# A change to a kernel

A Trainium2 kernel in Tile. Each change is traced through the code before it is run; then its result is given, and at the end why.

## The inputs

From the reference program:

~~~python
D_MODEL = 1024
BATCH = 1
SEQ = 2048
DEPTH = 2
N_MIXERS = 2
N_ATTN_LAYERS = (DEPTH + 1) // 2
N_POOL_LAYERS = DEPTH // 2
N_HEADS = 16
QK_NOPE_DIM = 64
QK_ROPE_DIM = 32
V_HEAD_DIM = 64
Q_LORA_RANK = 256
KV_LORA_RANK = 128
ROPE_THETA = 10000.0
Q_BLOCK = 128
POOL_WINDOWS = (2, 4, 8, 16)
N_POOL_GROUPS = 4
POOL_GROUP_DIM = D_MODEL // N_POOL_GROUPS
N_EXPERT_GROUPS = 8
EXPERTS_PER_GROUP = 8
N_EXPERTS = N_EXPERT_GROUPS * EXPERTS_PER_GROUP
TOP_K_IN_GROUP = 2
D_EXPERT = 256
EXPERT_BLOCK = 128
DEEPNORM_ALPHA = (2 * DEPTH) ** 0.25
DEEPNORM_BETA = (8 * DEPTH) ** -0.25
LN_EPS = 1e-5
RMS_EPS = 1e-6
kernel_name = 'mla_pool_hier_moe_deepnorm'
_drawn_inputs = setup_inputs
def setup_inputs(seed: int = 0) -> dict:
    key = jax.random.key(seed)
    ks = jax.random.split(key, 24)
    f32 = jnp.float32
    nrm = lambda k, shape, s: jax.random.normal(k, shape, f32) * s
    LAT = Q_LORA_RANK + KV_LORA_RANK + QK_ROPE_DIM
    return {
        'x': jax.random.normal(ks[0], (BATCH, SEQ, D_MODEL), f32),
        'positions': (jnp.arange(SEQ, dtype=jnp.int32)[None, :]
                      + jax.random.randint(ks[1], (BATCH, 1), 0, 4096, dtype=jnp.int32)),
        'ln_g': 1.0 + nrm(ks[2], (DEPTH, 2, D_MODEL), 0.02),
        'ln_b': nrm(ks[3], (DEPTH, 2, D_MODEL), 0.02),
        'mla_w_in': nrm(ks[4], (N_ATTN_LAYERS, D_MODEL, LAT), D_MODEL ** -0.5),
        'mla_q_norm': 1.0 + nrm(ks[5], (N_ATTN_LAYERS, Q_LORA_RANK), 0.02),
        'mla_w_uq': nrm(ks[6], (N_ATTN_LAYERS, Q_LORA_RANK, N_HEADS * (QK_NOPE_DIM + QK_ROPE_DIM)), Q_LORA_RANK ** -0.5),
        'mla_kv_norm': 1.0 + nrm(ks[7], (N_ATTN_LAYERS, KV_LORA_RANK), 0.02),
        'mla_w_ukv': nrm(ks[8], (N_ATTN_LAYERS, KV_LORA_RANK, N_HEADS * (QK_NOPE_DIM + V_HEAD_DIM)), KV_LORA_RANK ** -0.5),
        'mla_w_o': nrm(ks[9], (N_ATTN_LAYERS, N_HEADS * V_HEAD_DIM, D_MODEL), (N_HEADS * V_HEAD_DIM) ** -0.5 * DEEPNORM_BETA),
        'pool_w': nrm(ks[10], (N_POOL_LAYERS, N_POOL_GROUPS, POOL_GROUP_DIM, POOL_GROUP_DIM), POOL_GROUP_DIM ** -0.5 * DEEPNORM_BETA),
        'pool_b': nrm(ks[11], (N_POOL_LAYERS, D_MODEL), 0.02),
        'pool_scale': 1.0 + nrm(ks[12], (N_POOL_LAYERS, D_MODEL), 0.1),
        'moe_w_grp': nrm(ks[13], (DEPTH, D_MODEL, N_EXPERT_GROUPS), D_MODEL ** -0.5),
        'moe_b_grp': nrm(ks[14], (DEPTH, N_EXPERT_GROUPS), 0.01),
        'moe_w_exp': nrm(ks[15], (DEPTH, D_MODEL, N_EXPERTS), D_MODEL ** -0.5),
        'moe_b_exp': nrm(ks[16], (DEPTH, N_EXPERTS), 0.01),
        'moe_w1': nrm(ks[17], (DEPTH, N_EXPERTS, D_MODEL, D_EXPERT), D_MODEL ** -0.5),
        'moe_w3': nrm(ks[18], (DEPTH, N_EXPERTS, D_MODEL, D_EXPERT), D_MODEL ** -0.5),
        'moe_w2': nrm(ks[19], (DEPTH, N_EXPERTS, D_EXPERT, D_MODEL), D_EXPERT ** -0.5 * DEEPNORM_BETA),
    }
def setup_inputs(seed=0):
    import zlib
    import numpy as np
    out = dict(_drawn_inputs(seed))
    spreads = {}
    factors = {'mla_q_norm': 8.0,
     'mla_kv_norm': 8.0,
     'pool_b': 3.723,
     'moe_b_grp': 7.327,
     'moe_b_exp': 26.989}
    for name, (base, spread) in spreads.items():
        noise = np.random.default_rng([zlib.crc32(name.encode()), seed]).standard_normal(out[name].shape)
        drawn = base * np.exp(spread * noise) if base else spread * noise
        out[name] = __import__('jax').numpy.asarray(drawn.astype(out[name].dtype))
    for name, factor in factors.items():
        out[name] = (out[name] * factor).astype(out[name].dtype)
    return out
~~~

## The kernel

This version passes the check below. Parts that the changes do not touch are left out, as marked.

~~~python
import math
from contextlib import ExitStack
import numpy as np
import concourse.bass as bass
import concourse.tile as tile
from concourse import mybir
F32 = mybir.dt.float32
F32R = mybir.dt.float32r
BF16 = mybir.dt.bfloat16
I32 = mybir.dt.int32
U32 = mybir.dt.uint32
AF = mybir.ActivationFunctionType
ALU = mybir.AluOpType
AX = mybir.AxisListType
PSUM = bass.MemoryType.PSUM
DRAM = bass.MemoryType.DRAM
P = 128
S = 2048
D = 1024
NT = S // P
ND = D // P
NE = 64
NP = NE // 2
HP = P // 2
NFLEX = 3
# ... lines 26 to 31 stand in the diff
NF = F // P
EMPTY = 1.0e6
H = 16
DN = 64
DR = 32
DV = 64
QL = 256
KL = 128
LAT = QL + KL + DR
DQ = DN + DR
TB = 512
NB = S // TB
SCALE = DQ ** -0.5
# ... lines 45 to 49 left out
class Consts:
    pass
def make_consts(tc, pool):
    nc = tc.nc
    c = Consts()
    c.ident = pool.tile([P, P], F32, name="ident")
    nc.gpsimd.memset(c.ident, 1.0)
    nc.gpsimd.affine_select(c.ident, c.ident, pattern=[[-1, P]], compare_op=ALU.is_equal, fill=0.0,
                            base=0, channel_multiplier=1)
    c.ones = pool.tile([P, P], F32, name="ones")
    nc.gpsimd.memset(c.ones, 1.0)
# ... lines 61 to 63 left out
    nc.gpsimd.affine_select(c.trib, c.onesb, pattern=[[1, P]], compare_op=ALU.is_gt, fill=0.0,
                            base=0, channel_multiplier=-1)
    c.triinc = pool.tile([P, P], F32, name="triinc")
    nc.gpsimd.affine_select(c.triinc, c.ones, pattern=[[1, P]], compare_op=ALU.is_ge, fill=0.0,
                            base=0, channel_multiplier=-1)
    c.fold = pool.tile([P, P], F32, name="fold")
    nc.gpsimd.affine_select(c.fold[:, 0:HP], c.ones[:, 0:HP], pattern=[[-1, HP]], compare_op=ALU.is_equal, fill=0.0,
                            base=0, channel_multiplier=1)
    nc.gpsimd.affine_select(c.fold[:, HP:], c.ones[:, HP:], pattern=[[1, HP]], compare_op=ALU.is_equal, fill=0.0,
                            base=HP + 1 - P - HP, channel_multiplier=1)
    c.iotai = pool.tile([P, P], I32, name="iotai")
    nc.gpsimd.iota(c.iotai, pattern=[[1, P]], base=0, channel_multiplier=0)
# ... lines 76 to 78 left out
    nc.gpsimd.iota(c.toki, pattern=[[P, NT]], base=1, channel_multiplier=1)
# ... lines 80 to 95 left out
    for _ in range(n):
        yield
def split(nc, hi, lo, src, lo_engine=None):
    nc.scalar.copy(hi, src)
    (lo_engine or nc.vector).tensor_tensor(lo, src, hi.bitcast(F32), op=ALU.subtract)
# ... lines 101 to 111 left out
def rope_tables(tc, pool, w, positions, invf, rsign):
    nc = tc.nc
    g, v = nc.gpsimd, nc.vector
    cos_all = pool.tile([P, S], F32, name="cos")
    sin_all = pool.tile([P, S], F32, name="sin")
    fr = pool.tile([P, 2], F32, name="fr")
    nc.scalar.dma_start(fr[:, 0:1], invf)
    nc.scalar.dma_start(fr[:, 1:2], rsign)
    def block(b):
        sl = slice(b * TB, (b + 1) * TB)
        cos, sin = cos_all[:, sl], sin_all[:, sl]
        pi = w.tile([P, TB], I32, name="posi", bufs=1)
        nc.scalar.dma_start(pi, positions[sl].partition_broadcast(P))
        ang = w.tile([P, TB], F32, name="ang", bufs=1)
        g.tensor_scalar(ang, pi, fr[:, 0:1], 0.0, op0=ALU.mult, op1=ALU.add)
        k = w.tile([P, TB], F32, name="turns", bufs=1)
        magic = 12582912.0
        g.tensor_scalar(k, ang, 1.0 / TWO_PI, magic, op0=ALU.mult, op1=ALU.add)
        g.tensor_scalar(k, k, -magic, 1.0, op0=ALU.add, op1=ALU.mult)
        yield
        c1 = 6.28125
        c2 = float(np.float32(round((TWO_PI - c1) * 2 ** 21) / 2 ** 21))
        c3 = TWO_PI - c1 - c2
        for cc in (c1, c2, c3):
            v.scalar_tensor_tensor(ang, k, -cc, ang, op0=ALU.mult, op1=ALU.add)
        yield
        v.tensor_scalar(k, ang, PI_LO, -PI_LO, op0=ALU.min, op1=ALU.max)
        v.tensor_scalar(cos, ang, math.pi / 2, None, op0=ALU.add)
        v.tensor_scalar(ang, cos, math.pi, -TWO_PI, op0=ALU.is_gt, op1=ALU.mult)
        g.tensor_tensor(ang, cos, ang, op=ALU.add)
        yield
        v.tensor_scalar(ang, ang, PI_LO, -PI_LO, op0=ALU.min, op1=ALU.max)
        yield
        nc.scalar.activation(sin, k, AF.Sin)
        nc.scalar.activation(cos, ang, AF.Sin)
        yield
# ... lines 148 to 161 stand in the diff
            nc.sync.dma_start(xr[t], I["xT"][:, t * P:t * P + 256].rearrange("(k p) t -> p k t", p=P))
        def wtiles(pool, shape, nm):
            return [pool.tile(shape, F32R, name=nm + s, bufs=1) for s in "HL"]
        def wsplit(wt, ap, lo_engine=None, width=1024):
            for i in range(wt[0].shape[1]):
                for j in range(0, wt[0].shape[2], width):
                    n = min(width, wt[0].shape[2] - j)
                    raw = pa.tile([P, 1024], F32, name="wraw", bufs=3)
                    nc.sync.dma_start(raw[:, :n], ap[i * P:(i + 1) * P, j:j + n])
                    yield
                    split(nc, wt[0][:, i, j:j + n], wt[1][:, i, j:j + n], raw[:, :n], lo_engine)
        win = wtiles(pa, [P, ND, LAT], "win")
        wuq = wtiles(p1, [P, QL // P, H * DQ], "wuq")
        wkv = wtiles(p1, [P, 1, H * (DN + DV)], "wkv")
# ... lines 176 to 182 stand in the diff
            if t % 2 == 0 and t not in xr:
                load_x(t)
            yield from wait_stages(4)
            xH = pa.tile([P, ND, P], F32R, name="xH")
            xL = pa.tile([P, ND, P], F32R, name="xL")
            src = xr[t - t % 2][:, :, (t % 2) * P:(t % 2 + 1) * P]
            for h in range(2):
                hs = slice(4 * h, 4 * h + 4)
                split(nc, xH[:, hs], xL[:, hs], src[:, hs])
                yield
            pl = psa.tile([P, LAT], F32, name="pl")
            for k in range(ND):
                for n, (a, w) in enumerate(((xH, win[0]), (xL, win[0]), (xH, win[1]))):
                    nc.tensor.matmul(pl, a[:, k, :], w[:, k, :], start=(k == 0 and n == 0), stop=(k == ND - 1 and n == 2))
                if k % 2:
                    yield
            sq = pa.tile([P, QL], F32, name="sq", bufs=1)
            ss = pa.tile([P, 2], F32, name="ss")
            nc.scalar.activation(sq, pl[:, 0:QL], AF.Square, accum_out=ss[:, 0:1])
            nc.scalar.activation(sq[:, 0:KL], pl[:, QL:QL + KL], AF.Square, accum_out=ss[:, 1:2])
            yield
            rs = pa.tile([P, 2], F32, name="rs")
            for i, n in enumerate((QL, KL)):
                nc.vector.tensor_scalar(rs[:, i:i + 1], ss[:, i:i + 1], 1.0 / n, RMS_EPS, op0=ALU.mult, op1=ALU.add)
                rsqrt(nc, pa, rs[:, i:i + 1])
            yield
            ln = pa.tile([P, LAT], F32, name="ln")
            nc.vector.tensor_scalar(ln[:, QL:QL + KL], pl[:, QL:QL + KL], rs[:, 1:2], None, op0=ALU.mult)
            nc.vector.tensor_copy(ln[:, QL + KL:], pl[:, QL + KL:])
            nc.scalar.activation(ln[:, 0:QL], pl[:, 0:QL], AF.Copy, scale=rs[:, 0:1])
            yield
            if tt == 0:
                cc[b] = (p2.tile([P, 3, TB], F32R, name="cH"), p2.tile([P, 3, TB], F32R, name="cL"),
                         p2.tile([DR, TB], F32, name="kr", bufs=1))
            cH, cL, kr = cc[b]
            pc = psa.tile([P, 4, P], F32, name="pc")
            for i in range(3):
                nc.tensor.transpose(pc[:, i, :], ln[:, i * P:(i + 1) * P], c.ident)
            nc.tensor.transpose(pc[:DR, 3, :], ln[:, QL + KL:], c.ident)
            yield
            sl = slice(tt * P, (tt + 1) * P)
            for i in range(3):
                nc.scalar.activation(cH[:, i, sl], pc[:, i, :], AF.Copy, scale=gq[:, i:i + 1])
# ... lines 226 to 230 left out
        def proj(b, col, w, ks, c0):
            cH, cL, kr = cc[b]
            pt = ps.tile([P, TB], F32, name="pt", bufs=4)
# ... lines 234 to 260 left out
        def key(b, tb, i):
            pt = proj(b, i, wkv, 1, 2)
            yield
            yield from halves(pt, K[:, 2 * i:2 * i + 2, :, tb].rearrange("s h d t -> (h d) s t"))
        def query(b, tb, i):
            pt = proj(b, i, wuq, 2, 0)
            yield
            yield from halves(pt, QN[:, 2 * i:2 * i + 2, :, tb].rearrange("s h d t -> (h d) s t"))
        def query_rope(b, tb, i):
            pt = proj(b, H // 2 + i, wuq, 2, 0)
            yield
            y = p2.tile([P, TB], F32, name="qy")
            yield from rope(y, pt, P, tb)
            yield from halves(y, QR[:, 4 * i:4 * i + 4, :, tb].rearrange("s h d t -> (h d) s t"))
        def value(b, tb, tt):
            cH, cL, kr = cc[b]
            v = p2.tile([P, H * DV], F32, name="v")
            sl = slice(tt * P, (tt + 1) * P)
            pvs = []
            for j in range(2):
                pv = ps.tile([P, TB], F32, name="pt", bufs=4)
                pvs.append(pv)
                cs = slice(H * DN + j * TB, H * DN + (j + 1) * TB)
                for n, (a, w) in enumerate(((cH, wkv[0]), (cL, wkv[0]), (cH, wkv[1]))):
                    nc.tensor.matmul(pv, a[:, 2, sl], w[:, 0, cs], start=(n == 0), stop=(n == 2))
            yield
            nc.scalar.copy(v[:, 0:TB], pvs[0])
            nc.vector.tensor_copy(v[:, TB:], pvs[1])
            t0 = b * TB + tt * P
            nc.sync.dma_start(V[t0:t0 + P, :], v)
        def jobs(b):
            tb = slice(b * TB, (b + 1) * TB)
            a = (b, tb)
# ... lines 294 to 300 left out
        def at(slot, g):
            starts.setdefault(slot, []).append(g)
        load_x(0)
        at(0, wsplit(win, I["w_in"]))
        for t in range(4):
            at(4 + 4 * t, latents(t))
        at(10, wsplit(wkv, I["w_ukv"]))
        at(14, wsplit(wuq, I["w_uq"]))
        base = 4 + 4 * 3 + 17
        per = 27
        for b in range(NB):
            at(max(0, base + b * per - 10), rope_block(b))
            for i, j in enumerate(jobs(b)):
                at(base + b * per + i, j)
# ... lines 315 to 320 stand in the diff
        nc = tc.nc
        self.tc, self.nc, self.c = tc, nc, c
        self.work, self.psum = work, psum
        self.wr = pool.tile([P, ND, NG + NE], F32, name="wr")
        nc.sync.dma_start(self.wr[:, :, 0:NG], w_grp.rearrange("(k p) g -> p k g", p=P))
        nc.sync.dma_start(self.wr[:, :, NG:], w_exp.rearrange("(k p) g -> p k g", p=P))
        self.br = pool.tile([P, NG + NE], F32, name="br")
        nc.scalar.dma_start(self.br[:, 0:NG], b_grp.partition_broadcast(P))
        nc.scalar.dma_start(self.br[:, NG:], b_exp.partition_broadcast(P))
        self.ohsum = pool.tile([P, NE], BF16, name=f"ohsum{tag}")
        nc.gpsimd.memset(self.ohsum, 0.0)
        self.exp_ = pool.tile([P, NT, 2], F32, name=f"rexp{tag}")
        self.pos = pool.tile([P, NT, 2], F32, name=f"rpos{tag}")
        self.val = pool.tile([P, NT, 2, 2], F32, name=f"rval{tag}")
        for k in range(2):
            nc.gpsimd.tensor_scalar(self.val[:, :, k, 0], c.tok1, 1.0, float(k * S), op0=ALU.mult, op1=ALU.add)
        self.ptab = psum1.tile([P, 2, NE], F32, name="ptab")
    def tile(self, t, xT):
        nc, c, w = self.nc, self.c, self.work
        pl = self.psum.tile([P, NG + NE], F32, name="plog")
        for k in range(ND):
            nc.tensor.matmul(pl, xT(k), self.wr[:, k, :], start=(k == 0), stop=(k == ND - 1))
        yield
        lg = w.tile([P, NG + NE], F32, name="lg", bufs=4)
        nc.vector.tensor_tensor(lg, pl, self.br, op=ALU.add)
# ... lines 346 to 357 left out
        nc.scalar.activation(ge, lg[:, 0:NG], AF.Exp, bias=ngm, accum_out=gs)
        yield
        tmp = w.tile([P, NJ, NG], F32, name="esel", bufs=4)
        nc.vector.tensor_tensor(tmp, lg[:, NG:].rearrange("p (g j) -> p j g", g=NG),
                                goh.unsqueeze(1).broadcast_to([P, NJ, NG]), op=ALU.mult)
        es = w.tile([P, NJ], F32, name="es", bufs=4)
        nc.vector.tensor_reduce(es, tmp, axis=AX.X, op=ALU.add)
# ... lines 365 to 378 left out
        ps = w.tile([P, 1], F32, name="ps", bufs=4)
        nc.scalar.activation(pe, em[:, 0:2], AF.Exp, bias=nem, accum_out=ps)
        den = w.tile([P, 1], F32, name="den", bufs=4)
        nc.vector.tensor_tensor(den, ps, gs, op=ALU.mult)
# ... lines 383 to 397 left out
        nc.vector.tensor_tensor(rk, oh, pr.unsqueeze(1).broadcast_to([P, 2, NE]), op=ALU.mult)
        nc.vector.tensor_reduce(self.pos[:, t, :], rk, axis=AX.X, op=ALU.add)
        yield
        for k in range(2):
# ... lines 402 to 404 left out
            nc.vector.tensor_tensor(ov, oh[:, k, :].unsqueeze(1).broadcast_to([P, 2, NE]),
                                    self.val[:, t, k, :].unsqueeze(2).broadcast_to([P, 2, NE]), op=ALU.mult)
            nc.tensor.matmul(self.ptab, ohp, ov, start=(t == 0 and k == 0), stop=(t == NT - 1 and k == 1))
    def finish(self, pool, tag):
        nc, c, w = self.nc, self.c, self.work
        tab = w.tile([P, 2, NE], F32, name="ftab", bufs=1)
        nc.vector.tensor_copy(tab, self.ptab)
        pf = self.psum.tile([P, 2, NP], F32, name="plog")
        nc.tensor.matmul(pf, c.fold, tab[:, :, NP:], start=True, stop=True)
        fb = w.tile([P, 2, NP], F32, name="ffb", bufs=1)
        nc.vector.tensor_copy(fb, pf)
        sh, own = slice(HP, P), slice(0, HP)
        for v in range(2):
            nc.vector.scalar_tensor_tensor(fb[sh, v, :], tab[sh, 0, 0:NP], 0.5, fb[sh, v, :], op0=ALU.is_lt, op1=ALU.mult)
        self.gate = pool.tile([P, NE], F32, name=f"gate{tag}")
        nc.vector.tensor_copy(self.gate[:, 0:NP], tab[:, 1, 0:NP])
        nc.vector.tensor_copy(self.gate[own, NP:], fb[sh, 1, :])
        nc.vector.tensor_copy(self.gate[sh, NP:], fb[own, 1, :])
        val = w.tile([P, 2, NP], F32, name="fval", bufs=1)
        nc.gpsimd.memset(val, 0.0)
        nc.vector.tensor_copy(val[own, 0, :], tab[own, 0, 0:NP])
        nc.vector.tensor_tensor(val[sh, 0, :], tab[sh, 0, 0:NP], fb[sh, 0, :], op=ALU.add)
        nc.vector.tensor_copy(val[own, 1, :], fb[own, 0, :])
        self.isrc, self.idst = slot_rows(nc, w, pool, val.rearrange("p a b -> p (a b)"), NE, tag)
def slot_rows(nc, w, pool, val, n, tag):
# ... lines 430 to 432 left out
    nc.vector.tensor_scalar(em, v, 0.5, EMPTY, op0=ALU.is_lt, op1=ALU.mult)
    d = w.tile([P, n], F32, name="srd", bufs=1)
    nc.vector.scalar_tensor_tensor(d, v, -1.0, em, op0=ALU.add, op1=ALU.add)
    hi = w.tile([P, n], F32, name="srh", bufs=1)
    nc.vector.tensor_scalar(hi, d, S - 0.5, float(-S), op0=ALU.is_gt, op1=ALU.mult)
    s = w.tile([P, n], F32, name="srs", bufs=1)
    nc.vector.tensor_tensor(s, d, hi, op=ALU.add)
    idst = pool.tile([P, n], I32, name=f"idst{tag}")
    nc.vector.tensor_copy(idst, d)
# ... lines 442 to 605 stand in the diff
        nc.vector.tensor_scalar(nm, total[:, 0:1], total[:, 1:2], -1.0 / D, op0=ALU.add, op1=ALU.mult)
    else:
        nc.vector.tensor_scalar(nm, total, -1.0 / D, None, op0=ALU.mult)
    yield
    sq = w.tile([P, D], BF16, name="lnsq", bufs=1)
    rs = w.tile([P, 1], F32, name="lnrs", bufs=4)
    nc.scalar.activation(sq, z, AF.Square, bias=nm, accum_out=rs)
    yield
    nc.vector.tensor_scalar(rs, rs, 1.0 / D, LN_EPS, op0=ALU.mult, op1=ALU.add)
    rsqrt(nc, w, rs)
    nb = w.tile([P, 1], F32, name="lnnb", bufs=4)
    nc.vector.tensor_tensor(nb, nm, rs, op=ALU.mult)
    yield
    nc.scalar.activation(z, z, AF.Identity, bias=nb, scale=rs)
class Norm:
    def __init__(self, tc, pool, work, g, b, tag):
        nc = tc.nc
        self.nc, self.work = nc, work
        self.g = pool.tile([P, D], F32, name=f"lng{tag}")
        self.b = pool.tile([P, D], F32, name=f"lnb{tag}")
        nc.scalar.dma_start(self.g, g.partition_broadcast(P))
        nc.scalar.dma_start(self.b, b.partition_broadcast(P))
    def __call__(self, dst, z, total):
        nc = self.nc
        yield from normalize(nc, self.work, z, total)
# ... lines 631 to 634 left out
def transposed(nc, c, ps, work, x, out):
    xT = work.tile([P, ND, P], F32, name="rxT")
    out.append(xT)
    for half in range(2):
        pt = ps.tile([P, 4, P], F32, name="rpt", bufs=2)
        for j in range(4):
            k = half * 4 + j
            nc.tensor.transpose(pt[:, j, :], x[:, k * P:(k + 1) * P], c.ident)
        yield
        nc.scalar.copy(xT[:, half * 4:half * 4 + 4, :], pt)
class OutWeights:
    def __init__(self, tc, I, pool):
        self.nc, self.w_o = tc.nc, I["w_o"]
        self.parts = [self.pair(pool, k) for k in range(NWO)]
# ... lines 649 to 651 left out
    def fill(self, k, raw):
        self.nc.sync.dma_start(raw, self.w_o[k * P:(k + 1) * P, :])
        split(self.nc, *self.parts[k], raw)
def output_projection(tc, c, I, wo, OT, X1, rt_pool, prefetch):
    nc = tc.nc
    with ExitStack() as ctx:
        p1 = ctx.enter_context(tc.tile_pool(name="op1", bufs=1, reuse_waits="tile"))
        ps = ctx.enter_context(tc.tile_pool(name="op_ps", bufs=2, space=PSUM, reuse_waits="tile"))
        ps1 = ctx.enter_context(tc.tile_pool(name="op_ps1", bufs=1, space=PSUM, reuse_waits="tile"))
        w = ctx.enter_context(tc.tile_pool(name="op2", bufs=2, reuse_waits="tile"))
        for k in range(NWO, ND):
            wo.parts.append(wo.pair(p1, k))
            wo.fill(k, w.tile([P, D], F32, name="z", bufs=4))
        rt = Router(tc, c, rt_pool, w, ps, ps1, I["w_grp"][0], I["b_grp"][0], I["w_exp"][0], I["b_exp"][0], "0")
        norm = Norm(tc, p1, w, I["ln_g"][0, 0], I["ln_b"][0, 0], "00")
        def token_tile(t):
# ... lines 668 to 692 left out
            yield from rt.tile(t, lambda k: xT[0][:, k, :])
# ... lines 694 to 712 left out
class PoolMixer:
    def __init__(self, tc, c, I, pool):
        self.tc, self.c, self.I = tc, c, I
        self.band = [pool.tile([P, 4, P], F32, name=f"band{i}") for i in range(3)]
        self.pw = pool.tile([P, 4, 2, F], F32, name="pw")
        self.ag = pool.tile([P, D], F32, name="ag")
        self.gcol = pool.tile([P, ND], F32, name="gcol")
        self.cpair = pool.tile([P, D], F32R, name="cpair")
        self.csel = pool.tile([P, P], F32R, name="csel")
    def build(self, row, square):
        nc, c, I = self.tc.nc, self.c, self.I
# ... lines 724 to 728 left out
        for g, win in enumerate((2, 4, 8, 16)):
            yield
            first, same, before = (b[:, g, :] for b in self.band)
            nc.gpsimd.affine_select(same, c.ones, pattern=[[1, P]], compare_op=ALU.is_ge, fill=0.0,
                                    base=0, channel_multiplier=-1)
            nc.gpsimd.affine_select(same, same, pattern=[[-1, P]], compare_op=ALU.is_gt, fill=0.0,
                                    base=win, channel_multiplier=1)
# ... lines 736 to 742 left out
            nc.gpsimd.affine_select(before, before, pattern=[[-1, P]], compare_op=ALU.is_gt, fill=0.0,
                                    base=win - P, channel_multiplier=1)
# ... lines 745 to 764 left out
def pool_layer(tc, c, I, mixer, X1, Y, X3, rt_pool, prefetch):
    nc = tc.nc
    with ExitStack() as ctx:
        p1 = ctx.enter_context(tc.tile_pool(name="pl1", bufs=1, reuse_waits="tile"))
        ps = ctx.enter_context(tc.tile_pool(name="pl_ps", bufs=2, space=PSUM, reuse_waits="tile"))
        ps1 = ctx.enter_context(tc.tile_pool(name="pl_ps1", bufs=1, space=PSUM, reuse_waits="tile"))
        w = ctx.enter_context(tc.tile_pool(name="pl2", bufs=2, reuse_waits="tile"))
# ... lines 772 to 774 left out
        def token_tile(t):
# ... lines 776 to 785 left out
            for half in range(2):
                pt = ps1.tile([P, 4, P], F32, name="rpt", bufs=2)
                for j in range(4):
                    k = half * 4 + j
                    ks = slice(k * P, (k + 1) * P)
# ... lines 791 to 828 left out
class Moe:
    def __init__(self, tc, c, X, Y, w1, w3, w2, wpool, tag):
        self.tc, self.nc, self.c = tc, tc.nc, c
        self.X, self.Y = X, Y
        self.w1, self.w3, self.w2 = w1, w3, w2
        self.wpool, self.tag = wpool, tag
        self.ahead = 3
        self.w, self.scat = {}, []
# ... lines 837 to 868 left out
            pt = self.psum.tile([P, 4, P], F32, name="pt", bufs=2)
# ... lines 870 to 876 left out
        pt = self.psum.tile([P, ND, HP], F32, name="ptb", bufs=1)
# ... lines 878 to 896 left out
    def turn_h(self, h, which=0):
        nc = self.nc
        pt = self.psum.tile([P, NF, P], F32, name="pt2", bufs=1)
# ... lines 900 to 913 left out
            py = self.psum.tile([P, 512], F32, name="py", bufs=2)
# ... lines 915 to 926 left out
    def main(self, rt, pool, psum, aside=None):
# ... lines 928 to 939 left out
        for i in range(NE + 1):
            p, side = i // 2, i % 2
# ... lines 942 to 970 left out
    def counts(self):
# ... lines 972 to 991 left out
        nc.vector.tensor_reduce(ov, cmp, axis=AX.X, op=ALU.add)
# ... lines 993 to 997 left out
        member, after = col("member", NE), col("after", NE)
        nc.vector.tensor_scalar(member, c.iota[:NE, 0:NE], cum[:, 0:1], None, op0=ALU.is_ge)
        nc.vector.tensor_scalar(after, c.iota[:NE, 0:NE], cum[:, 1:2], None, op0=ALU.is_ge)
        nc.vector.tensor_tensor(member, member, after, op=ALU.subtract)
# ... lines 1002 to 1028 left out
    def table(self, expert, first, tag):
# ... lines 1030 to 1032 left out
        vs = pool.tile([P, NT * 2, 2], F32, name="vs", bufs=1)
# ... lines 1034 to 1037 left out
        pt = self.psum.tile([P, NF, P], F32, name="pt2", bufs=1)
# ... lines 1039 to 1048 left out
    def overflow(self):
# ... lines 1050 to 1052 left out
        with tc.If(n > 0):
# ... lines 1054 to 1058 left out
            for j in range(NFLEX + 1):
                if j < NFLEX:
                    h = self.up(xT.pop(j), 0, w[j][0], self.flex[j][0])
# ... lines 1062 to 1064 left out
                if j > 0:
                    self.scatter(self.down(hT.pop(j - 1), w[j - 1][1]), self.flex[j - 1][2])
# ... lines 1067 to 1069 left out
        with tc.For_i(0, n):
# ... lines 1071 to 1074 left out
            nc.vector.tensor_tensor(jm, self.bl, joh.unsqueeze(1).broadcast_to([P, 2, NE]), op=ALU.mult)
            eb = pool.tile([P, 2], F32, name="eb", bufs=1)
            nc.vector.tensor_reduce(eb, jm, axis=AX.X, op=ALU.add)
# ... lines 1078 to 1085 left out
def program(tc, I, out):
    nc = tc.nc
    with ExitStack() as ctx:
        dp = ctx.enter_context(tc.tile_pool(name="dram", bufs=1, space=DRAM))
        cp = ctx.enter_context(tc.tile_pool(name="consts", bufs=1, reuse_waits="tile"))
        X1 = dp.tile([S, D], F32, name="X1")
        X3 = dp.tile([S, D], F32, name="X3")
        Y = [dp.tile([2 * S, D], F32, name=f"Y{i}") for i in range(2)]
        QN = dp.tile([2, H, DN, S], F32, name="QN")
        QR = dp.tile([2, H, DR, S], F32, name="QR")
        K = dp.tile([2, H, DN, S], F32, name="K")
        KR = dp.tile([2, DR, S], F32, name="KR")
        V = dp.tile([S, H * DV], F32, name="V")
# ... lines 1099 to 1109 stand in the diff
            with tc.tile_pool(name="mp", bufs=2, reuse_waits="tile") as mp, tc.tile_pool(name="mps", bufs=2, space=PSUM, reuse_waits="tile") as mps:
                aside = mixer and mixer.build(lambda: mp.tile([P, D], F32, name="y", bufs=2),
                                              lambda: mp.tile([P, P], F32, name="ohv", bufs=2))
                moe[i].main(rt, mp, mps, aside)
                moe[i].overflow()
        rt = output_projection(tc, c, I, wo, OT, X1, rp, moe[0].prefetch())
        wos.close()
        with tc.tile_pool(name="mix", bufs=1, reuse_waits="tile") as mix:
            mixer = PoolMixer(tc, c, I, mix)
            experts(0, rt, mixer)
            rt = pool_layer(tc, c, I, mixer, X1, Y[0], X3, rp, moe[1].prefetch())
        experts(1, rt)
        with tc.tile_pool(name="fin1", bufs=1, reuse_waits="tile") as p1, tc.tile_pool(name="fin2", bufs=3, reuse_waits="tile") as w:
            norm = Norm(tc, p1, w, I["ln_g"][1, 1], I["ln_b"][1, 1], "11")
            def token_tile(t):
                sl = slice(t * P, (t + 1) * P)
                z = []
                yield from residual(nc, w, X3, Y[1], sl, z)
                o = w.tile([P, D], F32, name="fo")
                yield from norm(o, *z)
                nc.sync.dma_start(out[sl, :], o)
            run_slots({t: [token_tile(t)] for t in range(NT)})
def kernel(**inputs):
    import concourse.bacc as bacc
    from concourse.bass_utils import run_bass_kernel_spmd
    a = {k: np.asarray(v) for k, v in inputs.items()}
    w_in = a["mla_w_in"][0]
    w_uq = a["mla_w_uq"][0].reshape(QL, H, DQ)
    w_ukv = a["mla_w_ukv"][0].reshape(KL, H, DN + DV)
    rot = w_uq[:, :, DN:]
    freq = np.power(np.float32(10000.0), -np.arange(0, DR, 2, dtype=np.float32) / np.float32(DR))
    arrays = {
        "xT": a["x"][0].T,
        "x": a["x"][0],
        "positions": a["positions"][0],
        "invf": np.tile(freq, P // (DR // 2))[:, None],
        "rsign": np.tile(np.repeat(np.float32([-1, 1]), DR // 2), P // DR)[:, None],
        "w_in": w_in,
        "w_uq": np.concatenate([w_uq[:, :, :DN].reshape(QL, -1), rot.reshape(QL, -1)], axis=1),
        "w_ukv": np.concatenate([w_ukv[:, :, :DN].reshape(KL, -1), w_ukv[:, :, DN:].reshape(KL, -1)], axis=1),
# ... lines 1150 to 1167 left out
    I = {k[3:-5]: nc.dram_tensor(k, v.shape, mybir.dt.from_np(v.dtype), kind="ExternalInput").ap()
# ... lines 1169 to 1174 left out
~~~

## The check

Each version is built for the chip and then run in the instruction-level simulator with its race detector on. The run must end, and the outputs must be finite and agree with the reference within bounds. A version can fail by a data race, a semaphore race, a deadlock, NaN or inf, wrong values, a read of memory that it has not written, or a refusal by the build. The simulator fills memory that was never written with NaN and refuses most reads of bytes that still belong to an earlier tile. Tile gives a tile its slot at its first write; tiles of one tag take their slots in the order in which the code first writes them, while other ready work may be reordered; a deadlock over slots is found when the kernel is built. The race detector takes semaphore waits and drains, with what follows from them, as order. Queue order serves between TensorE's matmuls and transposes, except in the row-tile case below; on another engine it does not order a compute instruction's write after an earlier compute instruction's read, whatever the distance. It also counts as data races, when nothing orders them, two engines on one PSUM bank and 32-partition quadrant, reads included; two matmuls from different row tiles of one tiling mode into one bank and quadrant; and two Pool instructions in which different Q7 cores both read or both write the same 16 partitions, the cores being counted from each operand's start partition. A wait on an engine's compute instruction covers its earlier compute instructions. Most reads of SBUF or PSUM bytes last written under another tensor's name are refused, padding included.

## Change 1, to the kernel above

~~~diff
--- before.py
+++ after.py
@@ -26,6 +26,7 @@
 FLEX_AT = (12, 24, 36)
 FAR = 8192
 NWO = 5
+LATE = 2
 NG = 8
 NJ = 8
 F = 256
@@ -148,14 +149,14 @@
         g.tensor_scalar(sin, sin, fr[:, 1:2], 0.0, op0=ALU.mult, op1=ALU.add)
     return cos_all, sin_all, block
 SWAP = [(i + DR // 2) % DR for i in range(DR)]
-def projections(tc, c, I, QN, QR, K, KR, V):
+def projections(tc, c, I, QN, QR, K, KR, V, after):
     nc = tc.nc
-    with ExitStack() as ctx:
-        pa = ctx.enter_context(tc.tile_pool(name="pj0", bufs=2, reuse_waits="tile"))
-        p1 = ctx.enter_context(tc.tile_pool(name="pj1", bufs=1, reuse_waits="tile"))
-        p2 = ctx.enter_context(tc.tile_pool(name="pj2", bufs=2, reuse_waits="tile"))
-        psa = ctx.enter_context(tc.tile_pool(name="pj_ps0", bufs=2, space=PSUM, reuse_waits="tile"))
-        ps = ctx.enter_context(tc.tile_pool(name="pj_ps", bufs=2, space=PSUM, reuse_waits="tile"))
+    with ExitStack() as ctx, ExitStack() as ctxa:
+        pa = ctxa.enter_context(tc.tile_pool(name="pj0", bufs=2, reuse_waits="tile"))
+        psa = ctxa.enter_context(tc.tile_pool(name="pj_ps0", bufs=2, space=PSUM, reuse_waits="tile"))
+        p1 = ctx.enter_context(tc.tile_pool(name="pj1", bufs=1, side="right", reuse_waits="tile"))
+        p2 = ctx.enter_context(tc.tile_pool(name="pj2", bufs=2, side="right", reuse_waits="tile"))
+        ps = ctx.enter_context(tc.tile_pool(name="pj_ps", bufs=2, side="right", space=PSUM, reuse_waits="tile"))
         xr = {}
         def load_x(t):
             xr[t] = pa.tile([P, ND, 256], F32, name="xr")
@@ -176,7 +177,7 @@
         gq = p1.tile([P, 3], F32, name="gq")
         nc.scalar.dma_start(gq[:, 0:2], I["q_norm"].rearrange("(k p) -> p k", p=P))
         nc.scalar.dma_start(gq[:, 2:3], I["kv_norm"].rearrange("(k p) -> p k", p=P))
-        cos, sin, rope_block = rope_tables(tc, p1, p2, I["positions"], I["invf"], I["rsign"])
+        cos, sin, rope_block = rope_tables(tc, p1, pa, I["positions"], I["invf"], I["rsign"])
         cc = {}
         def latents(t):
             b, tt = divmod(t, TB // P)
@@ -315,6 +316,12 @@
             if b + 1 < NB:
                 for i in range(4):
                     at(base + b * per - 11 + 7 * i, latents(4 * b + 4 + i))
+        def behind():
+            ctxa.close()
+            for i, _ in enumerate(after()):
+                if i % 2:
+                    yield
+        at(base + 3 * per + LATE, behind())
         run_slots(starts)
 class Router:
     def __init__(self, tc, c, pool, work, psum, psum1, w_grp, b_grp, w_exp, b_exp, tag):
@@ -442,164 +449,184 @@
     isrc = pool.tile([P, n], I32, name=f"isrc{tag}")
     nc.vector.tensor_copy(isrc, s)
     return isrc, idst
-def attention(tc, c, QN, QR, K, KR, V, M, OT, wo):
-    nc = tc.nc
-    with ExitStack() as ctx:
-        p0 = ctx.enter_context(tc.tile_pool(name="at0", bufs=1, reuse_waits="tile"))
-        pq = ctx.enter_context(tc.tile_pool(name="atq", bufs=2, reuse_waits="tile"))
-        p1 = ctx.enter_context(tc.tile_pool(name="at1", bufs=1, reuse_waits="tile"))
-        p2 = ctx.enter_context(tc.tile_pool(name="at2", bufs=2, reuse_waits="tile"))
-        psm = ctx.enter_context(tc.tile_pool(name="at_psm", bufs=2, space=PSUM, reuse_waits="tile"))
-        pso = ctx.enter_context(tc.tile_pool(name="at_pso", bufs=2, space=PSUM, reuse_waits="tile"))
-        ps = ctx.enter_context(tc.tile_pool(name="at_ps", bufs=2, space=PSUM, reuse_waits="tile"))
-        identb = p0.tile([P, P], BF16, name="identb")
-        nc.vector.tensor_copy(identb, c.ident)
-        maskb = p0.tile([P, P], BF16, name="maskb")
-        nc.gpsimd.memset(maskb, 0.0)
-        nc.gpsimd.affine_select(maskb, maskb, pattern=[[-1, P]], compare_op=ALU.is_ge, fill=-1.0e30,
+class Attention:
+    def __init__(self, tc, c, QN, QR, K, KR, V, M, OT):
+        self.tc, self.nc, self.c = tc, tc.nc, c
+        self.QN, self.QR, self.K, self.KR, self.V, self.M, self.OT = QN, QR, K, KR, V, M, OT
+        self.kt, self.vs, self.qs, self.ready, self.live = {}, {}, {}, set(), {}
+        self.order = [(hp, b) for hp in range(H // 2) for b in range(NB)]
+        self.ctx = ExitStack()
+        self.maxima_of_all = self.all_maxima()
+    def pool(self, name, bufs, **kw):
+        return self.ctx.enter_context(self.tc.tile_pool(name=name, bufs=bufs, reuse_waits="tile", **kw))
+    def begin(self):
+        nc, c = self.nc, self.c
+        self.p0 = p0 = self.pool("at0", 1)
+        self.pq = self.pool("atq", 2)
+        self.psm = self.pool("at_psm", 2, space=PSUM)
+        self.identb = p0.tile([P, P], BF16, name="identb")
+        nc.vector.tensor_copy(self.identb, c.ident)
+        self.maskb = p0.tile([P, P], BF16, name="maskb")
+        nc.gpsimd.memset(self.maskb, 0.0)
+        nc.gpsimd.affine_select(self.maskb, self.maskb, pattern=[[-1, P]], compare_op=ALU.is_ge, fill=-1.0e30,
                                 base=0, channel_multiplier=1)
-        maskt = p0.tile([P, P], BF16, name="maskt")
-        nc.gpsimd.memset(maskt, 0.0)
-        nc.gpsimd.affine_select(maskt, maskt, pattern=[[1, P]], compare_op=ALU.is_ge, fill=-1.0e30,
+        self.maskt = p0.tile([P, P], BF16, name="maskt")
+        nc.gpsimd.memset(self.maskt, 0.0)
+        nc.gpsimd.affine_select(self.maskt, self.maskt, pattern=[[1, P]], compare_op=ALU.is_ge, fill=-1.0e30,
                                 base=0, channel_multiplier=-1)
-        kt = [(p0, p1)[i // 2].tile([DQ + 1, 2, S], F32R, name=f"k{i}") for i in range(4)]
-        for i in range(4):
-            nc.vector.memset(kt[i][DQ:DQ + 1, 0].bitcast(F32), 1.0)
-        vs, qs, ready = {}, {}, set()
-        def load_pair(hp, b):
-            tb = slice(b * TB, (b + 1) * TB)
-            if b == 0:
-                vs[hp] = pq.tile([P, NT, P], F32, name="vt")
-            for h in (2 * hp, 2 * hp + 1):
-                nc.sync.dma_start(kt[h % 4][0:DN, :, tb].bitcast(F32), K[:, h, :, tb].rearrange("s d t -> d s t"))
-                if h < 4:
-                    nc.sync.dma_start(kt[h][DN:DQ, :, tb].bitcast(F32), KR[:, :, tb].rearrange("s d t -> d s t"))
-            nc.sync.dma_start(vs[hp][:, 4 * b:4 * b + 4, :],
-                              V[tb, hp * P:(hp + 1) * P].rearrange("(t p) d -> p t d", p=P))
-        def load_queries(hp, b):
-            tb = slice(b * TB, (b + 1) * TB)
-            q = pq.tile([DQ + 1, 2, 2, TB], F32R, name="q", bufs=4)
-            qs[hp, b] = q
+        self.new_keys(p0, 0, 1)
+        self.load_queries(0, 0)
+        for b in range(NB - 1):
+            self.load_pair(0, b)
+            yield
+            for _ in range(8 * (b + 1) + 1):
+                next(self.maxima_of_all)
+                yield
+    def new_keys(self, pool, *heads):
+        for h in heads:
+            self.kt[h] = pool.tile([DQ + 1, 2, S], F32R, name=f"k{h}")
+            self.nc.vector.memset(self.kt[h][DQ:DQ + 1, 0].bitcast(F32), 1.0)
+    def load_pair(self, hp, b):
+        nc = self.nc
+        tb = slice(b * TB, (b + 1) * TB)
+        if b == 0:
+            self.vs[hp] = self.pq.tile([P, NT, P], F32, name="vt")
+        for h in (2 * hp, 2 * hp + 1):
+            kt = self.kt[h % 4]
+            nc.sync.dma_start(kt[0:DN, :, tb].bitcast(F32), self.K[:, h, :, tb].rearrange("s d t -> d s t"))
+            if h < 4:
+                nc.sync.dma_start(kt[DN:DQ, :, tb].bitcast(F32), self.KR[:, :, tb].rearrange("s d t -> d s t"))
+        nc.sync.dma_start(self.vs[hp][:, 4 * b:4 * b + 4, :],
+                          self.V[tb, hp * P:(hp + 1) * P].rearrange("(t p) d -> p t d", p=P))
+    def load_queries(self, hp, b):
+        nc = self.nc
+        tb = slice(b * TB, (b + 1) * TB)
+        self.qs[hp, b] = q = self.pq.tile([DQ + 1, 2, 2, TB], F32R, name="q", bufs=4)
+        for j in range(2):
+            nc.sync.dma_start(q[0:DN, j].bitcast(F32), self.QN[:, 2 * hp + j, :, tb].rearrange("s d t -> d s t"))
+            nc.sync.dma_start(q[DN:DQ, j].bitcast(F32), self.QR[:, 2 * hp + j, :, tb].rearrange("s d t -> d s t"))
+    def maxima(self, hp, b):
+        nc = self.nc
+        q = self.qs[hp, b]
+        mx = self.pq.tile([P, 2, 4, 4], F32, name="mx")
+        if b < 3:
+            nc.gpsimd.memset(mx, -3.0e38)
+        for tt in range(4):
             for j in range(2):
-                nc.sync.dma_start(q[0:DN, j].bitcast(F32), QN[:, 2 * hp + j, :, tb].rearrange("s d t -> d s t"))
-                nc.sync.dma_start(q[DN:DQ, j].bitcast(F32), QR[:, 2 * hp + j, :, tb].rearrange("s d t -> d s t"))
-        def maxima(hp, b):
-            q = qs[hp, b]
-            mx = pq.tile([P, 2, 4, 4], F32, name="mx")
-            if b < 3:
-                nc.gpsimd.memset(mx, -3.0e38)
-            for tt in range(4):
-                for j in range(2):
-                    kh = kt[(2 * hp + j) % 4]
-                    for ch in range(b + 1):
-                        n = TB if ch < b else (tt + 1) * P
-                        pm = psm.tile([P, TB], F32, name="pm", bufs=2)
-                        diag = ch == b
-                        nm = max(n, 2 * P)
-                        nc.tensor.matmul(pm[:, :nm], q[0:DQ, j, 0, tt * P:(tt + 1) * P],
-                                         kh[0:DQ, 0, ch * TB:ch * TB + nm], start=True, stop=not diag)
-                        if diag:
-                            nc.tensor.matmul(pm[:, n - P:n], identb, maskb, start=False, stop=True)
-                        nc.vector.tensor_reduce(mx[:, j, tt, ch:ch + 1], pm[:, :n], axis=AX.X, op=ALU.max)
-                        yield
-            mc = pq.tile([P, 2, 4], F32, name="mc")
-            nc.vector.tensor_reduce(mc, mx, axis=AX.X, op=ALU.max)
-            yield
-            pt = psm.tile([P, TB], F32, name="pm", bufs=2)
-            nc.tensor.transpose(pt[:8, :P], mc.rearrange("p j t -> p (j t)"), c.ident)
-            mr = pq.tile([8, P], F32R, name="mr")
-            nc.vector.tensor_scalar(mr, pt[:8, :P], -1.0, None, op0=ALU.mult)
-            nc.sync.dma_start(M[hp, b], mr.bitcast(F32))
-            ready.add((hp, b))
+                kh = self.kt[(2 * hp + j) % 4]
+                for ch in range(b + 1):
+                    n = TB if ch < b else (tt + 1) * P
+                    pm = self.psm.tile([P, TB], F32, name="pm", bufs=2)
+                    diag = ch == b
+                    nm = max(n, 2 * P)
+                    nc.tensor.matmul(pm[:, :nm], q[0:DQ, j, 0, tt * P:(tt + 1) * P],
+                                     kh[0:DQ, 0, ch * TB:ch * TB + nm], start=True, stop=not diag)
+                    if diag:
+                        nc.tensor.matmul(pm[:, n - P:n], self.identb, self.maskb, start=False, stop=True)
+                    nc.vector.tensor_reduce(mx[:, j, tt, ch:ch + 1], pm[:, :n], axis=AX.X, op=ALU.max)
+                    yield
+        mc = self.pq.tile([P, 2, 4], F32, name="mc")
+        nc.vector.tensor_reduce(mc, mx, axis=AX.X, op=ALU.max)
+        yield
+        pt = self.psm.tile([P, TB], F32, name="pm", bufs=2)
+        nc.tensor.transpose(pt[:8, :P], mc.rearrange("p j t -> p (j t)"), self.c.ident)
+        mr = self.pq.tile([8, P], F32R, name="mr")
+        nc.vector.tensor_scalar(mr, pt[:8, :P], -1.0, None, op0=ALU.mult)
+        nc.sync.dma_start(self.M[hp, b], mr.bitcast(F32))
+        self.ready.add((hp, b))
+        for j in range(2):
+            nc.sync.dma_start(q[DQ:DQ + 1, j, 0, :].bitcast(F32),
+                              self.M[hp, b, 4 * j:4 * j + 4].rearrange("t p -> (t p)").unsqueeze(0))
+    def all_maxima(self):
+        for i, x in enumerate(self.order):
+            if 0 < i + 1 < len(self.order) and self.order[i + 1] != (0, NB - 1):
+                self.load_queries(*self.order[i + 1])
+            yield from self.maxima(*x)
+    def finish(self, hp, b, po, acc):
+        nc = self.nc
+        yield
+        pl = self.ps.tile([P, TB], F32, name="sc", bufs=4)
+        for j in range(2):
+            nc.tensor.matmul(pl[j * DV:(j + 1) * DV, :], self.c.ones[:, 0:DV], acc[:, j], start=True, stop=True)
+        yield
+        rl = self.p2.tile([P, TB], F32, name="rl", bufs=1)
+        nc.vector.reciprocal(rl, pl)
+        yield
+        o = self.p2.tile([P, TB], F32, name="o", bufs=1)
+        nc.vector.tensor_tensor(o, po, rl, op=ALU.mult)
+        yield
+        t = self.p2.tile([P, 2, TB], F32R, name="ot")
+        split(nc, t[:, 0], t[:, 1], o, nc.gpsimd)
+        yield
+        queue = nc.scalar if (hp, b) == self.order[-1] else nc.sync
+        queue.dma_start(self.OT[:, hp * P:(hp + 1) * P, b * TB:(b + 1) * TB].rearrange("s d t -> d s t"), t.bitcast(F32))
+    def scores(self, hp, b, k):
+        nc = self.nc
+        q = self.qs[hp, b]
+        d = k - 4 * b
+        c0 = max(d, 0) * P
+        cm = min(c0, TB - 2 * P)
+        ks = slice(k * P, (k + 1) * P)
+        pe = self.p2.tile([P, 2, TB], F32, name="pe", bufs=4)
+        for j in range(2):
+            kk = self.kt[(2 * hp + j) % 4]
+            sc = self.ps.tile([P, TB], F32, name="sc", bufs=4)
+            nc.tensor.matmul(sc[:, cm:], kk[0:DQ, 0, ks], q[0:DQ, j, 1, cm:], start=True, stop=False)
+            nc.tensor.matmul(sc[:, cm:], kk[0:DQ, 1, ks], q[0:DQ, j, 0, cm:], start=False, stop=False)
+            nc.tensor.matmul(sc[:, cm:], kk[0:DQ + 1, 0, ks], q[0:DQ + 1, j, 0, cm:], start=False, stop=d < 0)
+            if d >= 0:
+                nc.tensor.matmul(sc[:, c0:c0 + P], self.identb, self.maskt, start=False, stop=True)
+            nc.scalar.activation(pe[:, j, c0:], sc[:, c0:], AF.Exp, scale=SCALE)
+        return pe, c0
+    def apply(self, hp, b, k, pe, c0):
+        nc = self.nc
+        if k == 0:
+            self.live[hp, b] = (self.pso.tile([P, TB], F32, name="po", bufs=2),
+                                self.p2.tile([P, 2, TB], F32, name="acc"))
+        po, acc = self.live[hp, b]
+        last = k == 4 * b + 3
+        for j in range(2):
+            nc.tensor.matmul(po[j * DV:(j + 1) * DV, c0:], self.vs[hp][:, k, j * DV:(j + 1) * DV], pe[:, j, c0:],
+                             start=(k == 0), stop=last)
+        if k == 0:
+            nc.gpsimd.tensor_scalar(acc, pe, 1.0, 0.0, op0=ALU.mult, op1=ALU.add)
+        else:
             for j in range(2):
-                nc.sync.dma_start(q[DQ:DQ + 1, j, 0, :].bitcast(F32),
-                                  M[hp, b, 4 * j:4 * j + 4].rearrange("t p -> (t p)").unsqueeze(0))
-        def finish(hp, b, po, acc):
-            yield
-            pl = ps.tile([P, TB], F32, name="sc", bufs=4)
-            for j in range(2):
-                nc.tensor.matmul(pl[j * DV:(j + 1) * DV, :], c.ones[:, 0:DV], acc[:, j], start=True, stop=True)
-            yield
-            rl = p2.tile([P, TB], F32, name="rl", bufs=1)
-            nc.vector.reciprocal(rl, pl)
-            yield
-            o = p2.tile([P, TB], F32, name="o", bufs=1)
-            nc.vector.tensor_tensor(o, po, rl, op=ALU.mult)
-            yield
-            t = p2.tile([P, 2, TB], F32R, name="ot")
-            split(nc, t[:, 0], t[:, 1], o, nc.gpsimd)
-            yield
-            last = (hp, b) == (H // 2 - 1, NB - 1)
-            (nc.scalar if last else nc.sync).dma_start(OT[:, hp * P:(hp + 1) * P, b * TB:(b + 1) * TB].rearrange("s d t -> d s t"), t.bitcast(F32))
-        steps = [(hp, b, k) for hp in range(H // 2) for b in range(NB) for k in range(4 * b + 4)]
-        live = {}
-        def scores(hp, b, k):
-            q = qs[hp, b]
-            d = k - 4 * b
-            c0 = max(d, 0) * P
-            cm = min(c0, TB - 2 * P)
-            ks = slice(k * P, (k + 1) * P)
-            pe = p2.tile([P, 2, TB], F32, name="pe", bufs=4)
-            for j in range(2):
-                kk = kt[(2 * hp + j) % 4]
-                sc = ps.tile([P, TB], F32, name="sc", bufs=4)
-                nc.tensor.matmul(sc[:, cm:], kk[0:DQ, 0, ks], q[0:DQ, j, 1, cm:], start=True, stop=False)
-                nc.tensor.matmul(sc[:, cm:], kk[0:DQ, 1, ks], q[0:DQ, j, 0, cm:], start=False, stop=False)
-                nc.tensor.matmul(sc[:, cm:], kk[0:DQ + 1, 0, ks], q[0:DQ + 1, j, 0, cm:], start=False, stop=d < 0)
-                if d >= 0:
-                    nc.tensor.matmul(sc[:, c0:c0 + P], identb, maskt, start=False, stop=True)
-                nc.scalar.activation(pe[:, j, c0:], sc[:, c0:], AF.Exp, scale=SCALE)
-            return pe, c0
-        def apply(hp, b, k, pe, c0):
-            if k == 0:
-                live[hp, b] = pso.tile([P, TB], F32, name="po", bufs=2), p2.tile([P, 2, TB], F32, name="acc")
-            po, acc = live[hp, b]
-            last = k == 4 * b + 3
-            for j in range(2):
-                nc.tensor.matmul(po[j * DV:(j + 1) * DV, c0:], vs[hp][:, k, j * DV:(j + 1) * DV], pe[:, j, c0:],
-                                 start=(k == 0), stop=last)
-            if k == 0:
-                nc.gpsimd.tensor_scalar(acc, pe, 1.0, 0.0, op0=ALU.mult, op1=ALU.add)
-            else:
-                for j in range(2):
-                    e = nc.vector if (2 * k + j) % 3 == 0 else nc.gpsimd
-                    e.tensor_tensor(acc[:, j, c0:], acc[:, j, c0:], pe[:, j, c0:], op=ALU.add)
-            return finish(hp, b, *live.pop((hp, b))) if last else None
-        order = [(hp, b) for hp in range(H // 2) for b in range(NB)]
-        def all_maxima():
-            for i, x in enumerate(order):
-                if i + 1 < len(order):
-                    load_queries(*order[i + 1])
-                yield from maxima(*x)
-        mg = all_maxima()
-        load_queries(0, 0)
-        for b in range(NB):
-            load_pair(0, b)
-        for _ in range(40):
-            next(mg)
+                e = nc.vector if (2 * k + j) % 3 == 0 else nc.gpsimd
+                e.tensor_tensor(acc[:, j, c0:], acc[:, j, c0:], pe[:, j, c0:], op=ALU.add)
+        return self.finish(hp, b, *self.live.pop((hp, b))) if last else None
+    def run(self, wo):
+        self.load_queries(0, NB - 1)
+        self.load_pair(0, NB - 1)
+        p1 = self.pool("at1", 1)
+        self.p2 = self.pool("at2", 2)
+        self.pso = self.pool("at_pso", 2, space=PSUM)
+        self.ps = self.pool("at_ps", 2, space=PSUM)
+        self.new_keys(p1, 2, 3)
+        steps = [(hp, b, k) for hp, b in self.order for k in range(4 * b + 4)]
         pending, active = [], []
         for i, (hp, b, k) in enumerate(steps):
             if i % 40 == 0 and 2 <= i // 40 < 2 + NWO:
-                raw = p2.tile([P, 2, TB], F32R, name="ot").bitcast(F32)
+                raw = self.p2.tile([P, 2, TB], F32R, name="ot").bitcast(F32)
                 wo.fill(i // 40 - 2, raw.rearrange("p a b -> p (a b)"))
             if k == 0 and hp + 1 < H // 2:
-                load_pair(hp + 1, b)
-            while (hp, b) not in ready:
-                next(mg)
-            pe, c0 = scores(hp, b, k)
+                self.load_pair(hp + 1, b)
+            while (hp, b) not in self.ready:
+                next(self.maxima_of_all)
+            pe, c0 = self.scores(hp, b, k)
             for _ in range(9 * (i + 1) // 4 - 9 * i // 4):
-                next(mg, None)
+                next(self.maxima_of_all, None)
             for g in list(active):
                 if next(g, g) is g:
                     active.remove(g)
             pending.append((hp, b, k, pe, c0))
             if len(pending) > 1:
-                g = apply(*pending.pop(0))
+                g = self.apply(*pending.pop(0))
                 if g:
                     active.append(g)
-        g = apply(*pending.pop(0))
-        for _ in g:
+        for _ in self.apply(*pending.pop(0)):
             pass
+        self.ctx.close()
 def normalize(nc, w, z, total):
     nm = w.tile([P, 1], F32, name="lnnm", bufs=4)
     if total.shape[1] == 2:
@@ -1099,11 +1126,12 @@
         M = dp.tile([H // 2, NB, 8, P], F32, name="M")
         OT = dp.tile([2, H * DV, S], F32, name="OT")
         c = make_consts(tc, cp)
-        projections(tc, c, I, QN, QR, K, KR, V)
         rp = ctx.enter_context(tc.tile_pool(name="rt", bufs=1, reuse_waits="tile"))
+        attn = Attention(tc, c, QN, QR, K, KR, V, M, OT)
+        projections(tc, c, I, QN, QR, K, KR, V, attn.begin)
         wos = ctx.enter_context(ExitStack())
         wo = OutWeights(tc, I, wos.enter_context(tc.tile_pool(name="wo", bufs=1, side="right", reuse_waits="tile")))
-        attention(tc, c, QN, QR, K, KR, V, M, OT, wo)
+        attn.run(wo)
         wp = ctx.enter_context(tc.tile_pool(name="wp", bufs=3, reuse_waits="tile"))
         moe = [Moe(tc, c, X, Y[i], I["w1"][i], I["w3"][i], I["w2"][i], wp, str(i)) for i, X in enumerate((X1, X3))]
         def experts(i, rt, mixer=None):
~~~

### Trace

1. The hunks, in the diff's order.
   - `LATE = 2` is a new constant.
   - `projections` takes `after`. `pa` and `psa` move to `ctxa`, while `p1`, `p2` and `ps` go to `side="right"`.
   - `rope_tables` takes its temporaries (`posi`, `ang`, `turns`) from `pa`.
   - `behind()` starts at slot `base + 3 * per + LATE`. It closes `ctxa` and advances `after()` two yields per slot.
   - `attention` becomes class `Attention`. `begin` loads blocks 0 to 2 of pair 0 and advances the maxima generator. `run` loads block 3, opens the other pools and runs the steps.
   - `program` opens `rp` before the projections and calls `attn.run(wo)`.

2. Is `pa` or `psa` used after `ctxa.close()`? With `base` = 33 and `per` = 27, closing is at slot base+83. The last latents, `latents(15)`, start at base + 2·27 - 11 + 21 = base+64. The passing schedule allows 17 slots for a tile (`4 + 4 * 3 + 17`), giving base+81. `rope_block(3)` starts at base+71 and has five yields in the printed part. Both end before base+83. The weight splits ended long before. Lines 234 to 260 (`rope`, `halves`) are not printed, so their pool stays unseen; no printed line shows a late use.

3. PSUM: `pl` and `pc` take 2+2 banks and `pt` takes 4, so 8. After the close, `pm` takes 2 of the 4 freed. In `run` the right pool is gone, and `pm` 2 + `po` 2 + `sc` 4 = 8. This matches the eight banks stated by the Trainium skill's PSUM page.

4. SBUF: the new left pools during projections hold `k0`, `k1` 32768 B, `vt` 16384, `q` 32768, masks 768 and about 1.3 KiB of small tiles, roughly 84000 B. The closed `pa` held `xr` 16384, `win` 26624, `wraw` 12288, `xH`/`xL` 16384, rope temporaries 6144, `ln` 3328 and `sq` 1024, roughly 82200 B. Growth is about 2 KiB here plus the few KiB of `rp`. The total cannot be formed because the `p2` tiles of lines 234 to 260 are left out. In `run` the pools are those of the old `attention`.

5. Are the DRAM rows written before `begin` loads them? Blocks 0 and 1 start at base and base+27, well before base+83. Block 2 starts its jobs from base+54. `load_pair(0, 2)` comes after 1+9+1+17 = 28 yields of `begin`, about 14 slots after base+83. The `jobs` lines are left out, but per = 27 separates the blocks. Block 3 is loaded only in `run`, after `run_slots` has ended. Tile orders these DRAM reads behind the writes traced earlier.

6. Does `begin` read keys it has loaded? `maxima(0, b)` yields 8·(b+1) times in the loop and once after `mc`: 9, 17, 25, 33 for b = 0 to 3, which is 84 per head pair. `begin` calls `next` 9, 17 and 25 times after the respective `load_pair`. The tenth `next` finishes (0,0) and enters (0,1), with block 1 loaded. `load_queries(0, 3)` is skipped at i = 2 and done in `run`. All reads of pair 0 follow their loads.

7. Is there a slot cycle on `q` (4 slots)? At step 0 of `run`, the 52nd `next` traces `load_queries(1, 0)`, the fifth `q`, before scores (0,0,1) to (0,0,3). Its slot is that of `q(0,0)`. Those scores need `sc`, `pe`, `k0`, `k1` and nothing from `q(1,0)`, so they may be scheduled while that DMA waits. No cycle follows.

8. Does the maxima generator stay behind the key loads in later pairs? The old code advanced it `for _ in range(40)` before the steps. The new count is 9+17+25 = 51. The rate per step is unchanged: `range(9 * (i + 1) // 4 - 9 * i // 4)`, which is 90 per 40 steps against 84 yields per pair. The lead therefore grows by 6 per pair.
   - `load_pair(hp + 1, b)` is traced at step 40·hp + {0, 4, 12, 24}. By then the `next` count is 51 + 90·hp + {0, 9, 27, 54}.
   - `maxima(hp + 1, b)` begins just after count 84·(hp+1) + {0, 9, 26, 51}.
   - First pair, hp = 0: 51 against 84, safe. Middle, hp = 3, b = 0: 321 against 336, safe. At hp = 5, b = 0: 501 against 504, safe; b = 3: 555 against 555, just safe.
   - Last, hp = 6, b = 0: 591 against 588. The reads come first.
   - With the old 40, hp = 6 gives 580 against 588, and for b = 3 it gives 634 against 639, so the passing code is safe.

9. Which reads are early? Step 239 makes 540 - 537 = 3 calls, numbers 589 to 591. Call 589 finishes (6,3) and runs the matmul of (7,0) with tt = 0, j = 0; 590 has j = 1; 591 has tt = 1, j = 0. They read `self.kt[(2 * hp + j) % 4]`, that is `kt[2]` and `kt[3]`, columns 0 onward. `load_pair(7, 0)` is traced only at step 240. The tiles still hold heads 10 and 11, loaded for pair 5. Tile takes program order, so it makes the load wait for these reads, not the reverse. Nothing is unwritten and no race exists; the keys are simply another head's.

   The extra `while (hp, b) not in self.ready` calls cannot lower the count. Blocks 1 to 3 of pair 7 also start early: 600 against 597, 618 against 614, 645 against 639. Each reaches at least one stale diagonal chunk (calls 599, 617, 643).

10. Does a wrong maximum matter? It is only the softmax shift, entering as row `DQ` of `q` times the ones row of `kt`. If the shift is close enough, the quotient is unchanged. The size of the scores decides. `mla_q_norm` and `mla_kv_norm` are multiplied by 8, so q and k entries have spread near 8. A dot product over 64 dimensions has spread near 8·64 = 512, and times `SCALE` = 96^-0.5 this is about 52. Token 0 of head 14 has one key: its shifted exponent is the difference of two independent values, spread about 74. The other early tokens have few keys and similar differences. Among 384 rows of block 0 with foreign maxima, some exceed +88, where fp32 `Exp` gives inf. Others lie so low that every term becomes 0.

11. The consequence in `finish`: an inf in `pe` reaches `po` and `acc`, and `po * reciprocal(pl)` becomes inf·0 = NaN. An all-zero row gives 0·inf, also NaN. `split` and `OT` carry it into the output projection. No clamp stands between in the printed lines.

12. Weighing: the close of `ctxa` and the pool stacks hold as far as printed. The SBUF total and the unseen `rope`/`halves` pools leave a small chance of a build refusal. The stale keys of pair 7 follow on every schedule, because they are a matter of traced order, and the scaled inputs turn them into overflow or empty sums. The forecast is that the build succeeds and inf or NaN appears in attention for heads 14 and 15.

Verdict before the run: it produces NaN or inf (chance of passing: 4 in 100).

### Result

The version produced NaN or inf.

~~~text
NonfiniteError: dt.float32@sc_10254_set:[[512, 128], [1, 512]]_acted has 1 nonfinite elements, 0.00152587890625%
~~~

## Trying a fix

Steps 8 to 10 found this: heads 14 and 15 get maxima from stale `kt`. The one nonfinite element among 128·512 (0.00152587890625%) in the activation on `sc_10254` fits an overflowed `Exp`. A repair must keep the generator behind every `load_pair`; matching its rate to 84 yields does.

~~~diff
--- before.py
+++ after.py
@@ -615,5 +615,5 @@
                 next(self.maxima_of_all)
             pe, c0 = self.scores(hp, b, k)
-            for _ in range(9 * (i + 1) // 4 - 9 * i // 4):
+            for _ in range(21 * (i + 1) // 10 - 21 * i // 10):
                 next(self.maxima_of_all, None)
             for g in list(active):
~~~

The rate becomes 84 calls per 40 steps. At the loads of pair hp+1 the count is 84·hp + {51, 59, 76, 101}, below 84·hp + {84, 93, 110, 135}. Readiness needs 84·hp + {10, 27, 52, 85}, so the `while` adds no calls. The lead stays at 51, inside the 40 to 82 of the passing code at pair starts, and no space changes. What remains is a changed interleaving, or a fault later than pair 7 that the overflow hid. Chance of passing: 88 in 100.

The patched version passed the check.

The pass confirms that the drift of 6 calls per pair, on top of the larger head start of 51, was the fault and that no later one was hidden behind it; the patched version was not run on a chip. The patch cures the fault: `maxima` again reads its own pair's keys. The reads of pair 7 that came before its loads are now traced behind them, so they wait for the loads instead of the loads waiting for them; no instruction is added, and the early start of `begin` is kept; it gives up only the growing lead of 6 calls per pair. No other printed place needs the same mend.

## Why change 1 failed

The deciding rule comes from the code: each read of a key chunk in `maxima` must be traced after the `load_pair` that brings that chunk of the same pair, or it reads whatever `kt` holds; Tile preserves the traced order, so the race detector has nothing to report.

Nothing in the kernel enforced this before the change. Only the smaller head start protected it, which left 580 calls below 588 at the last pair.

A chip, not run, would use the same foreign keys: real harm.

The trace in hindsight. The forecast was right. Steps 8 and 9 decided it; step 10 carried the stale shift to overflow. The first run confirms a nonfinite value at `Exp` and that the version built, closing the doubts of steps 4 and 12 about a refusal. The pass of the patched version, which changed nothing but the rate, confirms steps 8 and 9 and shows that the pool stacks, the close of `ctxa` and the early loads hold under the check. The NaN that step 11 derives in `finish`, and the all-zero rows, were not seen, since the message stops at the activation output. Step 2 rested on the unprinted `rope` and `halves`, step 4 on the unprinted `p2` tiles, and step 5 on the unprinted `jobs` lines. Step 10's spreads are estimates.

To carry over. When a change gives a generator a head start, recount its calls against its yields at every load it must follow, through the last pair: a per-step rate above the consumption lets the lead grow until it passes the loads.
